# A change to a kernel

A Trainium2 kernel in raw Bass. Each change is traced through the code before it is run; then its result is given, and at the end why.

## The inputs

From the reference program:

~~~python
D_MODEL = 1024
BATCH = 1
SEQ = 1024
DEPTH = 1
DEC_BATCH = 8
DEC_SEQ = 4
PAST_LEN = 256
PAGE_SIZE = 128
W_MIX = D_MODEL
W_A = W_MIX // 4
H_A = 4
DH_A = W_A // H_A
SB_QBLOCK = 128
SB_BIAS_INIT = -6.0
W_B = W_MIX // 4
G_B = 4
DG_B = W_B // G_B
GMLP_CHUNK = 128
W_C = W_MIX // 4
G_C = 4
DG_C = W_C // G_C
POOL_WINDOWS = (2, 4, 8, 16)
POOL_BUF = max(POOL_WINDOWS) - 1
W_D = W_MIX - W_A - W_B - W_C
H_D = 4
DK_D = W_D // H_D
DV_D = W_D // H_D
CONV_K = 4
DELTA_CHUNK = 64
N_MEM = 256
XA_HEADS = 4
XA_DH = D_MODEL // XA_HEADS
N_EXPERTS = 16
N_GROUPS = 4
EXPERTS_PER_GROUP = N_EXPERTS // N_GROUPS
TOP_K = 2
D_EXPERT = 256
ALPHA = (2 * DEPTH) ** 0.25
INIT_BETA = (8 * DEPTH) ** -0.25
LN_EPS = 1e-5
IN_SPLITS = (W_A, W_A, W_A, W_B, W_B, W_C, 3 * W_D, W_D, H_D, H_D)
N_IN = sum(IN_SPLITS)
kernel_name = 'hybrid_sb_gmlp_pool_gdn_moe_step'
~~~

The reference program's inputs, by name, type and shape:

~~~text
x_prompt: float32 [1, 1024, 1024]
x_sample: float32 [8, 4, 1024]
cache_sb_k: float32 [1, 20, 128, 4, 64]
cache_sb_v: float32 [1, 20, 128, 4, 64]
state_pool: float32 [1, 8, 15, 256]
state_conv: float32 [1, 8, 3, 768]
state_delta: float32 [1, 8, 4, 64, 64]
cache_mem_k: float32 [1, 8, 256, 4, 256]
cache_mem_v: float32 [1, 8, 256, 4, 256]
page_table: int32 [8, 2]
mem_prompt: float32 [1, 256, 1024]
ln0_g: float32 [1024]
ln0_b: float32 [1024]
w_in: float32 [1, 1024, 2568]
sb_bias: float32 [1, 4]
gmlp_ln_g: float32 [1, 4, 64]
gmlp_ln_b: float32 [1, 4, 64]
gmlp_ws: float32 [1, 4, 128, 128]
gmlp_bs: float32 [1, 4, 128]
pool_w: float32 [1, 4, 64, 64]
pool_gamma: float32 [1, 256]
conv_w: float32 [1, 4, 768]
dn_a_log: float32 [1, 4]
dn_dt_bias: float32 [1, 4]
dn_norm_g: float32 [1, 64]
w_out: float32 [1, 1024, 1024]
ln1_g: float32 [1, 1024]
ln1_b: float32 [1, 1024]
xa_wq: float32 [1, 1024, 1024]
xa_wk: float32 [1, 1024, 1024]
xa_wv: float32 [1, 1024, 1024]
xa_wo: float32 [1, 1024, 1024]
ln2_g: float32 [1, 1024]
ln2_b: float32 [1, 1024]
w_router: float32 [1024, 16]
router_bias: float32 [16]
ex_wg: float32 [1, 16, 1024, 256]
ex_wu: float32 [1, 16, 1024, 256]
ex_wd: float32 [1, 16, 256, 1024]
ln3_g: float32 [1, 1024]
ln3_b: float32 [1, 1024]
~~~

## The kernel

This version passes the check below. Parts that the changes do not touch are left out, as marked.

~~~python
from contextlib import ExitStack
import numpy as np
import concourse.bass as bass
from concourse import mybir
F32 = mybir.dt.float32
I32 = mybir.dt.int32
R32 = mybir.dt.float32r
ALU = mybir.AluOpType
ACT = mybir.ActivationFunctionType
AX = mybir.AxisListType.X
P = 128
D = 1024
KC = D // P
SEQ = 1024
NT = SEQ // P
DB, DS = 8, 4
NS = DB * DS
TOK = SEQ + NS
TILES = NT + 1
GRP = 3
GT = TOK // GRP
PAGE = 128
NPG = 2
HEADS = 4
# ... lines 25 to 32 left out
MOE_TILES = (2 * TOK - NE) // P + NE
ALPHA = float(2 ** 0.25)
LN_EPS = 1e-5
QA, KA, VA, UB, VB, XC, QKV, ZG, BD = 0, 256, 512, 768, 1024, 1280, 1536, 2304, 2560
# ... lines 37 to 65 left out
def pool_blocks():
# ... lines 67 to 70 left out
    for g, w in enumerate(WINDOWS):
# ... lines 72 to 80 left out
CONST_AT = {k: n * P for n, k in enumerate(CONSTS)}
POOL_AT = {k: n * P for n, k in enumerate(POOL_CONSTS)}
NCONST = len(CONSTS) * P
def route_blocks():
# ... lines 85 to 87 left out
    c = {
# ... lines 89 to 93 left out
        "token": np.where(token < TOK, token, 0),
        "valid": token < TOK,
# ... lines 96 to 102 left out
_INS = ['x_prompt', 'x_sample', 'cache_sb_k', 'cache_sb_v', 'state_pool', 'state_conv', 'state_delta',
        'cache_mem_k', 'cache_mem_v', 'page_table', 'mem_prompt', 'ln0_g', 'ln0_b', 'w_in', 'sb_bias',
# ... lines 105 to 107 left out
_OUTS = [('y_prompt', (1, SEQ, D)), ('y_sample', (DB, DS, D)),
# ... lines 109 to 115 left out
class Chain:
    def __init__(self, eng, sem):
        self.eng, self.sem, self.n = eng, sem, 0
    def __call__(self, ins):
        self.n += 1
        ins.then_inc(self.sem, 1)
        self.eng.wait_ge(self.sem, self.n)
class Ctx:
    pass
def setup(nc, ctx, T, O):
# ... lines 126 to 128 left out
    def sem(name):
        held.append(stack[0].enter_context(nc.semaphore(name)))
        return held[-1]
# ... lines 132 to 140 left out
    c.sem, c.renew_semaphores = sem, renew_semaphores
    c.ps = [ctx.enter_context(nc.psum_tensor(f"bank{b}", [P, 512], F32)) for b in range(8)]
    c.const = ctx.enter_context(nc.sbuf_tensor("const", [P, NCONST], F32))
    c.h = ctx.enter_context(nc.sbuf_tensor("h", [P, TILES, D], F32))
    c.hT = ctx.enter_context(nc.sbuf_tensor("hT", [P, KC, TOK], F32))
    c.small = ctx.enter_context(nc.sbuf_tensor("small", [P, 1024], F32))
    hT_at = nc.sbuf_base - 4 * KC * TOK - 4 * 1024
    AR = 31600
    arena_at = nc.sbuf_base
    c.arena = ctx.enter_context(nc.sbuf_tensor("arena", [P, AR], F32))
    assert nc.sbuf_base == arena_at + 4 * AR, (nc.sbuf_base, arena_at)
    c.at = {}
# ... lines 153 to 157 left out
    def place(**sizes):
        at = sizes.pop("start", 0)
        for k, n in sizes.items():
            assert at + n <= AR, (k, at, n)
            c.at[k] = (at, n)
            at += n
        return at
    def A(k):
        a, n = c.at[k]
        return c.arena[:, a:a + n]
    def rounded(name, key):
        a, n = c.at[key]
        return nc.alloc_sbuf_tensor_at(name, [P, n], R32, offset=arena_at + 4 * a)[:, :]
    c.place, c.A, c.rounded = place, A, rounded
    h_at = hT_at - 4 * TILES * D
    def rounded_in_h(name, at, n):
        return nc.alloc_sbuf_tensor_at(name, [P, n], R32, offset=h_at + 4 * at)[:, :]
    c.rounded_in_h = rounded_in_h
    c.hT_rest = nc.alloc_sbuf_tensor_at("hT_rest", [P, KC * TOK], R32, offset=hT_at)[:, :].rearrange("p (k t) -> p k t", k=KC)
    c.hT_high = nc.alloc_sbuf_tensor_at("hT_high", [P, KC * TOK], R32, offset=hT_at)[:, :].rearrange("p (k t) -> p k t", k=KC)
# ... lines 178 to 211 left out
def stage_entry(c):
    nc, T, O, K = c.nc, c.T, c.O, c.K
    c.free_at = c.place(kT=2 * TOK, vtok=TILES * 256, zT=2 * TOK)
# ... lines 215 to 221 stand in the diff
    vg = c.A("vg").rearrange("p (i n) -> p i n", i=TILES)
    xc = c.A("xc").rearrange("p (i n) -> p i n", i=TILES)
    wt = c.A("wtok").rearrange("p (k n) -> p k n", k=KC)
    ktok = c.A("ktok").rearrange("p (s n) -> p s n", s=2)
    g, b = c.A("lng"), c.A("lnb")
# ... lines 227 to 233 left out
    s = c.sem
    x_in = [s(f"e_x{n}") for n in range(3)]
    h_out = s("e_h")
    w_in, const_in, ln_in = s("e_w"), s("e_const"), s("e_ln")
# ... lines 238 to 242 left out
    w_view = T['w_in'][0].rearrange("(k p) n -> p k n", p=P)
    with nc.Block() as block:
        @block.sync
        def _(sp):
            for i in range(TILES):
                sp.dma_start(h[0:rows(i), i, :], x_tile(T, i)).then_inc(x_in[min(i // 2, 2)], 16)
                if i == 0:
                    sp.dma_start(g, row_bc(T['ln0_g'])).then_inc(ln_in, 16)
                    sp.dma_start(b, row_bc(T['ln0_b'])).then_inc(ln_in, 16)
                if i == 1:
# ... lines 253 to 258 stand in the diff
                sp.wait_ge(kv_out, 2 * i + 2)
                if i < NT:
                    ko = O['sb_k_prompt'][0, 0, i * P:(i + 1) * P].rearrange("t h d -> t (h d)")
                    vo = O['sb_v_prompt'][0, 0, i * P:(i + 1) * P].rearrange("t h d -> t (h d)")
# ... lines 263 to 265 left out
                sp.dma_start(ko, ktok[0:rows(i), i % 2, :]).then_inc(stored[i % 2], 16)
# ... lines 267 to 295 left out
        def _(act):
# ... lines 297 to 301 left out
            def evac(i):
# ... lines 303 to 307 left out
                nc.scalar.copy(ktok[0:r, i % 2, :], ps[2 + 4 * (i % 2)][0:r, 0:256]).then_inc(kv_out, 1)
# ... lines 309 to 339 left out
        def _(pe):
# ... lines 341 to 351 left out
            def project(i):
                r = rows(i)
                pe.wait_ge(hT_ok, 2 * i + 2)
                for bank, col, n, out_sem, free in ((2 + 4 * (i % 2), 0, 512, proj_kv, kv_out),
# ... lines 356 to 362 left out
                    for k in range(KC):
                        last = nc.tensor.matmul(ps[bank][0:r, 0:n], hT[:, k, i * P:i * P + r],
                                                wt[:, k, col:col + n], start=(k == 0), stop=(k == KC - 1))
                    last.then_inc(out_sem, 1)
            def turn_k(i):
# ... lines 368 to 371 left out
                for q in range(2):
                    last = nc.tensor.transpose(ps[5][:, q * r:(q + 1) * r], ktok[0:r, i % 2, q * P:(q + 1) * P],
# ... lines 374 to 376 left out
            pe.wait_ge(w_in, 48)
# ... lines 378 to 384 left out
def stage_features(c):
    nc, T, O, K = c.nc, c.T, c.O, c.K
    KA_ = 5
    c.place(start=c.scratch, ring=2 * KC * P, rhigh=2 * KC * P, glng=256, glnb=256, hTh=KA_ * TOK)
    rview = lambda x: x.rearrange("p (s k n) -> p s k n", s=2, k=KC)
    ring, wlow, whigh = rview(c.A("ring")), rview(c.rounded("f_w_low", "ring")), rview(c.rounded("f_w_high", "rhigh"))
    part = [(c.rounded("f_h_high_a", "hTh").rearrange("p (k t) -> p k t", k=KA_), slice(0, KA_)),
            (c.rounded_in_h("f_h_high_b", 4096, (KC - KA_) * TOK).rearrange("p (k t) -> p k t", k=KC - KA_), slice(KA_, KC))]
# ... lines 393 to 400 left out
    plan = ([(QKV + P * n, qkvT[:, n], "copy") for n in range(6)] + [(ZG + P * n, zT[:, n], "silu") for n in range(2)]
# ... lines 402 to 409 left out
    y = spare[:, 2048:4096].rearrange("p (s t) -> p s t", s=2)
    xs, tail = c.xs, c.tail
    G0 = 4096 + (KC - KA_) * TOK
    c.ws = spare[:, G0:G0 + 512].rearrange("p (g s) -> p g s", g=HEADS)
# ... lines 414 to 420 stand in the diff
    c.gp_in, pw_zero = s("g_load"), s("g_zero")
    cs_in, cw_mm, cw_ok, staged, conv_ok, silu_ok = (s("f_cs"), s("f_cwmm"), s("f_cwok"), s("f_staged"),
                                                            s("f_conv"), s("f_silu"))
    dve_chain, act_chain = s("f_dve"), s("f_act")
    w_view = T['w_in'][0].rearrange("(k p) n -> p k n", p=P)
# ... lines 426 to 429 left out
    with nc.Block() as block:
        @block.sync
        def _(sp):
# ... lines 433 to 439 stand in the diff
                if n == 5:
                    sp.dma_start(c.ws, T['gmlp_ws'][0].rearrange("g t s -> t g s")).then_inc(c.gp_in, 16)
                    sp.dma_start(c.bs[0:1, :], T['gmlp_bs'].rearrange("a g s -> a (g s)")).then_inc(c.gp_in, 16)
# ... lines 443 to 482 left out
        def _(act):
            link = Chain(act, act_chain)
            def conv_silu(n):
                act.wait_ge(conv_ok, n + 1)
                nc.scalar.activation(qkvT[:, n, 0:SEQ], y[:, n % 2, :], ACT.Silu).then_inc(silu_ok, 1)
                nc.scalar.activation(qkvT[:, n, SEQ:TOK].rearrange("p (b t) -> p b t", b=DB), ys[:, n], ACT.Silu).then_inc(silu_ok, 1)
# ... lines 489 to 492 left out
            def round_w(n):
                act.wait_ge(w_in[n % 2], 16 * (n // 2 + 1))
                nc.scalar.copy(whigh[:, n % 2], ring[:, n % 2]).then_inc(wh_ok, 1)
# ... lines 496 to 500 left out
            for n, (_, dst, how) in enumerate(plan):
# ... lines 502 to 527 left out
        def _(dve):
# ... lines 529 to 531 left out
            def low_h(g):
                t = slice(g * GT, (g + 1) * GT)
                for m, (high, ks) in enumerate(part):
                    dve.wait_ge(hh_ok, 2 * g + m + 1)
                    nc.vector.tensor_tensor(hlow[:, ks, t], hT[:, ks, t], high[:, :, t].bitcast(F32), ALU.subtract).then_inc(hl_ok, 1)
            def low_w(n):
                dve.wait_ge(wh_ok, n + 1)
                nc.vector.tensor_tensor(wlow[:, n % 2], ring[:, n % 2], whigh[:, n % 2].bitcast(F32), ALU.subtract).then_inc(wl_ok, 1)
# ... lines 540 to 554 left out
            for n in range(6):
# ... lines 556 to 560 left out
                nc.vector.tensor_copy(xs[:, n, :, 3:7], qkvT[:, n, SEQ:TOK].rearrange("p (b t) -> p b t", b=DB)).then_inc(staged, 1)
                nc.vector.tensor_copy(tail[:, n, :], qkvT[:, n, SEQ - 3:TOK]).then_inc(staged, 1)
# ... lines 563 to 584 left out
def stage_gate_and_pool(c):
    nc, T, O, K = c.nc, c.T, c.O, c.K
    c.place(start=c.scratch, wsT=HEADS * P, wsS=HEADS * NS, bsb=2 * P, bsbS=2 * NS, dT=2 * 256, mix=256, ws4=128)
# ... lines 588 to 595 left out
    c.place(start=c.at["ws4"][0] + 128, bands=len(POOL_CONSTS) * P)
# ... lines 597 to 600 left out
    s = c.sem
# ... lines 602 to 723 left out
def stage_stick_prompt(c):
    nc, K = c.nc, c.K
    c.place(start=c.after_q, qz=2 * 512, bias=512, zb=3 * 512, tmp=2 * 512, sp=3 * 512, att=2 * 512, ssum=3 * 512,
            sb=HEADS)
    def ring(name, n):
        return c.A(name).rearrange("p (s h q) -> p s h q", s=n, h=HEADS)
    qz, zb, tmp, sp_, att, ssum = ring("qz", 2), ring("zb", 3), ring("tmp", 2), ring("sp", 3), ring("att", 2), ring("ssum", 3)
# ... lines 731 to 735 left out
    s = c.sem
# ... lines 737 to 741 left out
    last_of = [max(n for n, x in enumerate(steps) if x[0] == qb) for qb in range(NT)]
    def head4(bank):
        return ps[bank][:, :].rearrange("p (h q) -> p h q", h=HEADS)
    with nc.Block() as block:
        @block.sync
        def _(sp):
# ... lines 748 to 752 left out
            for g in range(DB * NPG):
                page = sp.value_load(ids[0:1, g:g + 1], min_val=0, max_val=n_phys - 1)
                for q, (src, done) in enumerate((('cache_sb_k', c.k_pages_in), ('cache_sb_v', c.v_pages_in))):
# ... lines 756 to 903 left out
def stage_stick_sample(c):
    nc, T, K = c.nc, c.T, c.K
    HQ = HEADS * NS
    c.place(start=c.after_q, kTs=DB * NPG * 256, qzs=HQ, biasS=HQ, sb=HEADS,
# ... lines 908 to 914 left out
    s = c.sem
# ... lines 916 to 922 left out
    with nc.Block() as block:
# ... lines 924 to 927 left out
        def _(pe):
# ... lines 929 to 951 left out
            for pair in range(2):
                last = nc.tensor.matmul(ps[5][0:NS, pair * 64:(pair + 1) * 64], kT[:, pair, SEQ:TOK],
# ... lines 954 to 994 left out
        def _(dve):
# ... lines 996 to 998 left out
            nc.vector.tensor_copy(qzs[0:DH, 0:4:2, :], qT[0:DH, :, SEQ:TOK]).then_inc(q_ok, 1)
            nc.vector.tensor_copy(qzs[DH:P, 1:4:2, :], qT[DH:P, :, SEQ:TOK]).then_inc(q_ok, 1)
# ... lines 1001 to 1028 left out
            for half in range(2):
                q = slice(half * DH, (half + 1) * DH)
                nc.vector.tensor_copy(oT[q, 0:2, SEQ:TOK], ov[q, :, half, :]).then_inc(out_ok, 1)
def stage_delta_inputs(c):
    nc, T, O, K = c.nc, c.T, c.O, c.K
    c.place(start=0, dnorm=1, SQ=2 * TOK)
    c.place(start=c.free_at + 6 * TOK, stp=768, sts=768, rn=3 * GT, rows4=8)
# ... lines 1036 to 1039 left out
    def col():
        return c.new_small(NC).rearrange("p (i h) -> p i h", i=TILES)
    c.beta, c.g, c.log_decay, c.be, c.kgf = col(), col(), col(), col(), col()
    tx, tl = col(), col()
# ... lines 1044 to 1047 left out
    s = c.sem
# ... lines 1049 to 1053 left out
    with nc.Block() as block:
# ... lines 1055 to 1066 left out
        def _(pe):
# ... lines 1068 to 1072 left out
            for q, (a, b) in enumerate((("cum64", "cum4"), ("blk64", "blk4"))):
# ... lines 1074 to 1089 left out
        def _(act):
            link = Chain(act, act_chain)
            nc.scalar.preload_act_table_set(EXPLN)
            for n, (bank, r, dst, w) in enumerate(((1, 3, stp[0:3, 0:512], 512), (2, 3, stp[0:3, 512:768], 256),
# ... lines 1094 to 1153 left out
def stage_delta(c):
    nc, T, O, K = c.nc, c.T, c.O, c.K
    kept = dict(u=256, wT=256, eg=256)
    c.place(start=0, dnorm=1, SQ=2 * TOK, S=2 * P, dS=2 * P, **{f"{k}{u}": n for u in range(2) for k, n in kept.items()})
# ... lines 1158 to 1164 stand in the diff
        return B[k][u].rearrange(h4, h=h)
    odT = c.A("SQ").rearrange("p (c t) -> p c t", c=2)
    S = c.A("S").rearrange("p (c n) -> p c n", c=2)
    dS = c.A("dS").rearrange("p (c n) -> p c n", c=2)
    c.place(start=c.at["kvt0"][0], rsq=2 * TOK, rrn=2 * TOK)
# ... lines 1170 to 1176 stand in the diff
    Sn = c.A("Sn").rearrange("p (h b n) -> p h b n", h=HEADS, b=DB)
    qkvT, zT, oT = c.qkvT, c.zT, c.hT
    ps = c.ps
    LV = {i: ((2, 4, 8, 16, 32) if i < NT else (2,)) for i in range(TILES)}
    groups = [(0, 1), (2, 3), (4, 5), (6, 7), (8,)]
    number, n = {}, 0
    for grp in groups:
# ... lines 1184 to 1188 left out
    s = c.sem
    sx = {k: s("d_" + k) for k in ("zero", "kvt", "kvc", "gcum", "G", "dif", "ddve", "eg", "dexp", "dmask", "kz", "kk", "L",
                                   "intra", "X1", "Xt", "Y1", "Lb", "P", "Pc", "YX", "Y", "scaled", "uw", "uc", "qg",
                                   "vW", "vn", "o", "oc", "S", "dve", "act", "init", "sload", "swS", "swc", "swt",
                                   "svn", "svx", "so", "soc", "sdS", "sSn", "ost", "rs", "rss", "rrn", "rout", "zq", "hin")}
# ... lines 1194 to 1206 left out
    with nc.Block() as block:
        @block.gpsimd
        def _(pool):
            for nm in ("kz", "qz", "kg", "vz"):
                for u in range(2):
# ... lines 1212 to 1217 stand in the diff
                    u = lane(i)
                    pool.wait_ge(sx["dexp"], 2 * i + 2)
                    for q, (nm, m) in enumerate((("DL", low), ("DT", cum))):
# ... lines 1221 to 1232 left out
                        dst = B["Lb"][lane(i)].rearrange("p (s n) -> p s n", s=2)[:, l % 2, :]
                        nc.gpsimd.tensor_tensor(v4(dst, i)[0:r], v4(B["L"][lane(i)], i)[0:r], m, ALU.mult).then_inc(sx["Lb"], 1)
                        pool.wait_ge(sx["Lb"], number[(i, l)])
# ... lines 1236 to 1251 stand in the diff
                    nc.tensor.matmul(bk(i, 0)[:, 0:4 * r], K("ones", r, P), B["gcum"][lane(i)][0:r, 0:4 * r],
                                     start=True, stop=True).then_inc(sx["G"], 1)
                for i in grp:
# ... lines 1255 to 1296 left out
                for i in grp:
                    r = rows(i)
                    pe.wait_ge(sx["scaled"], 4 * i + 4)
# ... lines 1300 to 1304 left out
                    for hd in range(HEADS):
                        q = (hd % 2) * DH
                        last = nc.tensor.matmul(bk(i, 0)[q:q + DH, (hd // 2) * r:(hd // 2 + 1) * r],
                                                B["kbe"][lane(i)][0:r, hd * DH:(hd + 1) * DH], Y[0:r, hd, :],
# ... lines 1309 to 1314 stand in the diff
                        pe.wait_ge(sx["qg"], i + 1)
                        wT, qg = v2(B["wT"][u], i), v2(B["qg"][u], i)
                        vz = V("vz", u)
                        dT = V("DT", u)
                        kg = B["kg"][u].rearrange("p (s n) -> p s n", s=2)
                        for cc in range(2):
                            e = 2 * i + cc
                            if e >= 1:
                                pe.wait_ge(sx["S"], e)
                            for pair in range(2):
                                last = nc.tensor.matmul(bk(i, 0)[:, pair * P:(pair + 1) * P], wT[:, pair, :], S[:, pair, :],
# ... lines 1326 to 1328 left out
                            if e >= 1:
                                pe.wait_ge(sx["oc"], e)
                            out = lambda pair: bk(i, 1)[:, pair * CH:(pair + 1) * CH]
                            for pair in range(2):
                                nc.tensor.matmul(out(pair), S[:, pair, :], qg[:, pair, t], start=(pair == 0), stop=False,
# ... lines 1334 to 1348 left out
                else:
                    i = NT
                    pe.wait_ge(sx["uc"], 2 * i + 2)
# ... lines 1352 to 1354 left out
                    for pair in range(2):
                        for b in range(DB):
                            t = slice(b * DS, (b + 1) * DS)
                            last = nc.tensor.matmul(ps[4][:, pair * NS + b * DS:pair * NS + (b + 1) * DS], SS[:, b, pair, :],
# ... lines 1359 to 1361 left out
                    for pair in range(2):
                        last = nc.tensor.transpose(ps[5][0:NS, pair * P:(pair + 1) * P], wSs[:, pair, :], K("ident"))
# ... lines 1364 to 1366 left out
                    for pair in range(2):
# ... lines 1368 to 1371 left out
                        for b in range(DB):
                            t = slice(b * DS, (b + 1) * DS)
                            last = nc.tensor.matmul(ps[6][:, pair * NS + b * DS:pair * NS + (b + 1) * DS], SS[:, b, pair, :],
                                                    qg[:, pair, t], start=False, stop=(b == DB - 1), skip_group_check=True)
                    last.then_inc(sx["so"], 1)
                    for hd in range(HEADS):
                        bank = (7, 1, 2, 5)[hd]
                        pe.wait_ge(sx["svx"], hd + 1)
                        nc.tensor.matmul(ps[bank][:, :], B["kg"][0][0:NS, (hd // 2) * P:(hd // 2 + 1) * P],
                                         Vx[0:NS, hd].rearrange("p b n -> p (b n)"), start=True, stop=True).then_inc(sx["sdS"], 1)
# ... lines 1382 to 1386 left out
                        pe.wait_ge(sx["rrn"], g + 1)
                    nc.tensor.matmul(bank[:, 0:GT], K("blk64"), c.rsq[:, n, g * GT:(g + 1) * GT], start=True,
                                     stop=True).then_inc(sx["rss"], 1)
        @block.scalar
# ... lines 1391 to 1401 stand in the diff
                    G = v4(bk(i, 0), i)
                    eg = v2(B["eg"][lane(i)], i)
                    for half in range(2):
                        q = slice(half * DH, (half + 1) * DH)
# ... lines 1406 to 1417 left out
                        nc.scalar.copy(B["Pm"][lane(i)][0:r, 0:4 * r], bk(i, 0)[0:r, 0:4 * r]).then_inc(sx["Pc"], 1)
                for i in grp:
                    r = rows(i)
                    act.wait_ge(sx["uw"], i + 1)
# ... lines 1422 to 1427 stand in the diff
                            nc.scalar.copy(odT[:, :, i * P + cc * CH:i * P + (cc + 1) * CH],
                                           bk(i, 1)[:, 0:P].rearrange("p (c t) -> p c t", c=2)).then_inc(sx["oc"], 1)
                else:
                    act.wait_ge(sx["swS"], 1)
                    nc.scalar.copy(wSs, ps[4][:, 0:2 * NS].rearrange("p (c t) -> p c t", c=2)).then_inc(sx["swc"], 1)
                    act.wait_ge(sx["so"], 1)
                    nc.scalar.copy(odT[:, :, SEQ:TOK], ps[6][:, 0:2 * NS].rearrange("p (c t) -> p c t", c=2)).then_inc(sx["oc"], 1)
            act.wait_ge(sx["oc"], 2 * NT + 1)
# ... lines 1436 to 1441 left out
                    link(nc.scalar.activation(t, ps[(0, 3, 4)[g]][:, 0:GT], ACT.Ln, bias=c.eps6, scale=1.0 / DH))
                    nc.scalar.activation(t, t, ACT.Exp, scale=-0.5).then_inc(sx["rrn"], 1)
        @block.vector
# ... lines 1445 to 1456 stand in the diff
                    if i == NT:
                        for nm in ("kz", "qz"):
                            nc.vector.memset(B[nm][0], 0.0).then_inc(sx["zq"], 1)
                        dve.wait_ge(sx["zq"], 2)
                    for nm, ch in (("kz", 2), ("qz", 0)):
                        z = v4(B[nm][u], i)
# ... lines 1463 to 1468 stand in the diff
                    dve.wait_ge(sx["G"], i + 1)
                    gcb = c.log_decay[0:r, i, :].unsqueeze(2).to_broadcast([r, HEADS, r])
                    d = v4(B["gcum"][u], i)[0:r]
# ... lines 1472 to 1475 left out
                for i in grp:
# ... lines 1477 to 1480 left out
                    def by(col):
                        return col[0:r, i, :].unsqueeze(2).to_broadcast([r, HEADS, DH])
                    hd_view = lambda ap: ap.rearrange("p (h d) -> p h d", h=HEADS)
                    nc.vector.tensor_tensor(hd_view(B["vb"][u])[0:r], kv[0:r, 1], by(c.beta), ALU.mult).then_inc(sx["scaled"], 1)
                    nc.vector.tensor_tensor(hd_view(B["kbe"][u])[0:r], kv[0:r, 0], by(c.be), ALU.mult).then_inc(sx["scaled"], 1)
                    kg = B["kg"][u].rearrange("p (s h d) -> p s h d", s=2, h=HEADS)
                    if i < NT:
                        for cc in range(2):
                            q = slice(cc * CH, (cc + 1) * CH)
                            nc.vector.tensor_tensor(kg[q, cc], kv[q, 0], c.kgf[q, i, :].unsqueeze(2).to_broadcast([CH, HEADS, DH]),
                                                    ALU.mult).then_inc(sx["scaled"], 1)
                    else:
                        nc.vector.tensor_tensor(kg[0:r, 0], kv[0:r, 0], by(c.kgf), ALU.mult).then_inc(sx["scaled"], 2)
# ... lines 1494 to 1511 left out
                for l in range(len(LV[grp[0]])):
                    for i in grp:
# ... lines 1514 to 1519 left out
                            dve.wait_ge(sx["X1"], i + 1)
                        nc.vector.tensor_tensor(Y, Y, bk(i, 1)[0:r, 0:4 * r], ALU.subtract).then_inc(sx["Y"], 1)
                        nc.vector.tensor_tensor(X, X, bk(i, 2)[0:r, 0:4 * r], ALU.subtract).then_inc(sx["Y"], 1)
# ... lines 1523 to 1528 stand in the diff
                        eg = v2(B["eg"][u], i)
                        dve.wait_ge(sx["uc"], 2 * i + 2)
                        for cc in range(2):
# ... lines 1532 to 1543 left out
                                                         K("blk64").unsqueeze(1).to_broadcast([P, 2, P]), ALU.mult))
                            for pair in range(2):
                                ins = nc.vector.scalar_tensor_tensor(S[:, pair, :], S[:, pair, :],
                                                                     eg[:, pair, cc * CH + CH - 1:cc * CH + CH], dS[:, pair, :],
# ... lines 1548 to 1556 stand in the diff
                    dve.wait_ge(sx["uc"], 2 * i + 2)
                    for hd in range(HEADS):
                        hh = hd % 2
                        ins = nc.vector.tensor_tensor(V("vz", 0)[0:NS, hd, hh * DH:(hh + 1) * DH],
# ... lines 1561 to 1565 left out
                    for hd in range(HEADS):
                        hh = hd % 2
                        vn = V("vz", 0)[0:NS, hd, hh * DH:(hh + 1) * DH].unsqueeze(1).to_broadcast([NS, DB, DH])
                        nc.vector.tensor_tensor(Vx[0:NS, hd], vn, sel.unsqueeze(2).to_broadcast([NS, DB, DH]),
                                                ALU.mult).then_inc(sx["svx"], 1)
                    eg = v2(B["eg"][0], i)
                    for hd in range(HEADS):
# ... lines 1573 to 1575 left out
                        link(nc.vector.tensor_tensor(Sn[q, hd], SS[q, :, pair, q], gl, ALU.mult))
                        dve.wait_ge(sx["sdS"], hd + 1)
                        bank = (7, 1, 2, 5)[hd]
                        nc.vector.tensor_tensor(Sn[q, hd], ps[bank][q, :].rearrange("p (b n) -> p b n", b=DB), Sn[q, hd],
# ... lines 1580 to 1588 left out
        def _(sp):
            sp.dma_start(c.h[:, 0:NT, :], c.tokens_dram[0:SEQ, :].rearrange("(i p) d -> p i d", p=P)).then_inc(sx["hin"], 16)
            sp.dma_start(c.h[0:NS, NT, :], c.tokens_dram[SEQ:TOK, :]).then_inc(sx["hin"], 16)
            sp.wait_ge(sx["sSn"], 1)
            for hd in range(HEADS):
                q = slice((hd % 2) * DH, (hd % 2 + 1) * DH)
                for b in range(DB):
                    sp.dma_start(SS[q, b, hd // 2, q], T['state_delta'][0, b, hd]).then_inc(sx["sload"], 16)
            for hd in range(HEADS):
                q = slice((hd % 2) * DH, (hd % 2 + 1) * DH)
                sp.dma_start(O['delta_prompt'][0, 0, hd], S[q, hd // 2, q]).then_inc(sx["soc"], 16)
            for hd in range(HEADS):
                q = slice((hd % 2) * DH, (hd % 2 + 1) * DH)
                sp.wait_ge(sx["ost"], hd + 1)
                sp.dma_start(O['delta_sample'][0, :, hd].rearrange("b k v -> k b v"), Sn[q, hd]).then_inc(sx["soc"], 16)
# ... lines 1604 to 1609 left out
def stage_residual(c, tag, src, weight, gain, shift, split):
    nc, T, O, K = c.nc, c.T, c.O, c.K
    c.place(start=c.res_at, rw=KC * D, rwh=KC * D, rg=D, rb=D)
    c.place(start=c.split_at, sh=2 * D, sl=2 * D)
# ... lines 1614 to 1619 left out
    s = lambda n: c.sem(f"{tag}_{n}")
    w_in = [s(f"w{n}") for n in range(4)]
# ... lines 1622 to 1633 left out
    with nc.Block() as block:
        @block.sync
        def _(sp):
            for n in range(4):
                sp.dma_start(piece(w, n), piece(wv, n)).then_inc(w_in[n], 16)
# ... lines 1639 to 1720 left out
        def _(act):
# ... lines 1722 to 1729 left out
            for n in range(4):
                act.wait_ge(w_in[n], 16)
# ... lines 1732 to 1747 left out
def load_query_chunk(c, sp, n):
    ring = c.A("qring").rearrange("p (s k n) -> p s k n", s=4, k=KC)
    wv = c.T['xa_wq'][0].rearrange("(k p) n -> p k n", p=P)
    sp.dma_start(ring[:, n % 4], wv[:, :, n * P:(n + 1) * P]).then_inc(c.q_in[n % 4], 16)
def stage_memory(c):
    nc, T, O, K = c.nc, c.T, c.O, c.K
    c.place(start=0, KT=KC * NMEM, Vm=2 * D, qXT=KC * TOK)
    c.place(start=4096, Km=2 * D, mem=2 * D, memT=KC * NMEM, halves=3 * KC * 512)
# ... lines 1756 to 1761 left out
    s = lambda n: c.sem(f"m_{n}")
    w_in = [s(f"w{n}") for n in range(3)]
    c.place(start=c.at["halves"][0] + 4096, qring=4 * KC * P, qhigh=4 * KC * P)
# ... lines 1765 to 1767 left out
    with nc.Block() as block:
        @block.sync
        def _(sp):
            sp.dma_start(mem, T['mem_prompt'][0].rearrange("(m p) n -> p m n", p=P)).then_inc(mem_in, 16)
            for n in range(4):
# ... lines 1773 to 1775 left out
                sp.dma_start(w[:, n % 3], src[:, :, (n % 2) * 512:(n % 2 + 1) * 512]).then_inc(w_in[n % 3], 16)
# ... lines 1777 to 1779 left out
            for n, (name, t) in enumerate((('mem_k_prompt', Km), ('mem_v_prompt', Vm))):
# ... lines 1781 to 1784 left out
        def _(pe):
# ... lines 1786 to 1795 left out
            for u in range(8):
                half, m = u // 2, u % 2
                pe.wait_ge(w_in[half % 3], 16 * (half // 3 + 1))
# ... lines 1799 to 1822 left out
def stage_queries(c):
    nc, T = c.nc, c.T
    rview = lambda x: x.rearrange("p (s k n) -> p s k n", s=4, k=KC)
    ring, low, high = rview(c.A("qring")), rview(c.rounded("q_w_low", "qring")), rview(c.rounded("q_w_high", "qhigh"))
# ... lines 1827 to 1829 left out
    s = lambda n: c.sem(f"q_{n}")
    w_in, prod, evac, high_ok, low_ok = c.q_in, s("prod"), s("evac"), s("high"), s("low")
    with nc.Block() as block:
# ... lines 1833 to 1851 left out
        def _(dve):
            for n in range(KC):
                dve.wait_ge(high_ok, n + 1)
                nc.vector.tensor_tensor(low[:, n % 4], ring[:, n % 4], high[:, n % 4].bitcast(F32), ALU.subtract).then_inc(low_ok, 1)
        @block.scalar
        def _(act):
            def round_chunk(n):
                act.wait_ge(w_in[n % 4], 16 * (n // 4 + 1))
                nc.scalar.copy(high[:, n % 4], ring[:, n % 4]).then_inc(high_ok, 1)
# ... lines 1861 to 1868 left out
def stage_cross(c):
    nc, T, O, K = c.nc, c.T, c.O, c.K
    c.place(start=4096 + KC * TOK, xp=2 * D, xpT=D, Kb=2 * 2 * D, KTb=2 * 2 * D, Vb=2 * 2 * D, sS=256, xps=256, xpTs=256)
# ... lines 1872 to 1876 left out
    Vh = c.hT.rearrange("p k t -> p (k t)")[:, 0:8 * D].rearrange("p (s m n) -> p s m n", s=4, m=2)
# ... lines 1878 to 1885 left out
    s = lambda n: c.sem(f"x_{n}")
# ... lines 1887 to 1894 left out
    with nc.Block() as block:
# ... lines 1896 to 1909 left out
        def _(pe):
# ... lines 1911 to 1920 left out
            def sample_scores(b):
                pe.wait_ge(kT_ok, 4 * b + 4)
                for m in range(2):
                    for hd in range(HEADS):
                        at = m * P + b * HEADS * DS + hd * DS
                        for dc in range(2):
                            last = nc.tensor.matmul(ps[7][:, at:at + DS], KTb[:, b % 2, 2 * hd + dc, m * P:(m + 1) * P],
# ... lines 1928 to 1984 left out
            for b in range(DB):
                pe.wait_ge(v_in[b % VS], 16 * (b // VS + 1))
                for k in range(KC):
                    at = b * HEADS * DS + (k // 2) * DS
                    for m in range(2):
                        last = nc.tensor.matmul(ps[6][:, k * NS + b * DS:k * NS + (b + 1) * DS],
                                                Vb[b % VS][:, m, k * P:(k + 1) * P], xpTs[:, m * P + at:m * P + at + DS],
# ... lines 1992 to 2029 left out
        def _(dve):
# ... lines 2031 to 2068 left out
            nc.vector.tensor_copy(qXT[:, :, SEQ:TOK], ps[6][:, 0:KC * NS].rearrange("p (k t) -> p k t", k=KC)).then_inc(x_ok, 1)
def expert_slots(c):
    EW = KC * DE
    c.place(start=0, xw=4 * 3 * EW)
    c.xw = c.A("xw").rearrange("p (s n) -> p s n", s=4)
    c.xw_in = [c.sem(f"x_w{u}") for u in range(4)]
def load_expert(c, sp, e):
    EW = KC * DE
    for q, name in enumerate(('ex_wg', 'ex_wu', 'ex_wd')):
        sp.dma_start(c.xw[:, e % 4, q * EW:(q + 1) * EW], c.T[name][0, e].rearrange("(p k) f -> p (k f)", p=P))\
            .then_inc(c.xw_in[e % 4], 16)
def stage_route(c):
# ... lines 2081 to 2083 left out
    c.place(start=3 * 3 * KC * DE, lT=TOK, sel=TE, sc=TE, cmpa=TE * 4, cmpb=TE * 4,
# ... lines 2085 to 2097 left out
    s = lambda n: c.sem(f"r_{n}")
# ... lines 2099 to 2102 left out
    with nc.Block() as block:
        @block.sync
        def _(sp):
# ... lines 2106 to 2108 left out
            sp.dma_start(c.tokens_dram[SEQ:TOK, :], h[0:NS, NT, :]).then_inc(h_out, 16)
# ... lines 2110 to 2124 left out
            nc.tensor.matmul(ps[1][:, 0:TE], K("before"), c.A("mask"), start=True, stop=False)
# ... lines 2126 to 2144 left out
        def _(dve):
# ... lines 2146 to 2192 left out
            for q, m in enumerate((mask0, mask1)):
# ... lines 2194 to 2219 left out
            for q, m in enumerate((mask0, mask1)):
# ... lines 2221 to 2243 left out
def stage_experts(c):
# ... lines 2245 to 2249 left out
    x = free[:, 0:2 * D].rearrange("p (s d) -> p s d", s=2)
    xT = free[:, 2 * D:4 * D].rearrange("p (s k t) -> p s k t", s=2, k=KC)
    y = free[:, 4 * D:6 * D].rearrange("p (s d) -> p s d", s=2)
    sg = free[:, 6 * D:6 * D + 2 * DE].rearrange("p (s f) -> p s f", s=2)
    hid = free[:, 6 * D + 2 * DE:6 * D + 4 * DE].rearrange("p (s f) -> p s f", s=2)
    hidT = free[:, 6 * D + 4 * DE:6 * D + 6 * DE].rearrange("p (s j t) -> p s j t", s=2, j=2)
    ps, h = c.ps, c.h
    s = lambda n: c.sem(f"x{n}")
# ... lines 2258 to 2262 left out
    x_turned, up, sig, hid_ok, hid_turned, hidT_ok, down, scaled = (
        s("xturned"), s("up"), s("sig"), s("hid"), s("hturned"), s("hidT"), s("down"), s("scaled"))
# ... lines 2265 to 2267 left out
    with nc.Block() as block:
# ... lines 2269 to 2287 left out
        def _(pe):
            def expert(t):
                return pe.value_load(c.tile_expert[0:1, bass.ds(t, 1)], min_val=0, max_val=NE - 1)
            def turn_x(j, u):
                t = j * U + u
                pe.wait_ge(x_in[u % 2], 16 * (j * 2 + u // 2 + 1))
                for q in range(2):
                    if not (isinstance(j, int) and t < 1):
                        pe.wait_ge(xT_ok[q], t)
                    for k in range(4):
                        last = nc.tensor.transpose(ps[XT[q]][:, k * P:(k + 1) * P], x[:, u % 2, slice(4 * q + k, D, KC)],
# ... lines 2299 to 2396 left out
        def _(dve):
# ... lines 2398 to 2403 left out
            def finish(t, j2, u, first):
# ... lines 2405 to 2407 left out
                nc.vector.tensor_copy(y[:, u % 2, 512:D], ps[DNB[1]][:, :]).then_inc(y_ok[1], 1)
# ... lines 2409 to 2415 left out
            nc.vector.tensor_scalar(h[:, 0:NT, :], h[:, 0:NT, :], ALPHA, None, ALU.mult).then_inc(scaled, 1)
            nc.vector.tensor_scalar(h[0:NS, NT, :], h[0:NS, NT, :], ALPHA, None, ALU.mult).then_inc(scaled, 1)
# ... lines 2418 to 2425 left out
def stage_combine(c):
    nc, T, O = c.nc, c.T, c.O
    S = 6
    c.place(start=0, z=S * D, cg=D, cb=D)
    z = c.A("z").rearrange("p (s d) -> p s d", s=S)
    g, b = c.A("cg"), c.A("cb")
    h = c.h
    s = lambda n: c.sem(f"c_{n}")
    z_in = [s(f"z{n}") for n in range(S)]
    ln_in, summed, stats, scaled, gained, normed, stored, dve_chain, act_chain = (
        s("ln"), s("summed"), s("stats"), s("scaled"), s("gained"), s("normed"), s("stored"), s("dve"), s("act"))
    with nc.Block() as block:
# ... lines 2438 to 2447 left out
        def _(gp):
            def gather(n):
                i, q = n // 2, n % 2
                if n >= S:
                    gp.wait_ge(summed, n - S + 1)
                r = rows(i)
                gp.indirect_dma_start(z[0:r, n % S, :], None, c.rows_dram.rearrange("s p d -> (s p) d"),
                                      bass.IndirectOffsetOnAxis(ap=c.slot[0:r, q * TILES + i:q * TILES + i + 1], axis=0))\
                    .then_inc(z_in[n % S], 16)
            for n in range(S):
                gather(n)
            gp.wait_ge(ln_in, 32)
            for i in range(TILES):
                for n in (S + 2 * i, S + 2 * i + 1):
# ... lines 2462 to 2467 left out
        def _(dve):
            link = Chain(dve, dve_chain)
            def sum_up(i):
                r = rows(i)
                for q in range(2):
                    n = 2 * i + q
                    dve.wait_ge(z_in[n % S], 16 * (n // S + 1))
                    if q == 1:
                        dve.wait_ge(summed, n)
                    nc.vector.scalar_tensor_tensor(h[0:r, i, :], z[0:r, n % S, :], c.gate[0:r, q * TILES + i:q * TILES + i + 1],
                                                   h[0:r, i, :], ALU.mult, ALU.add).then_inc(summed, 1)
                dve.wait_ge(summed, 2 * i + 2)
                if i >= 2:
                    dve.wait_ge(scaled, i - 1)
                ln_stats(nc, link, h, i, c.st[:, i % 2, :], c.mv[:, i % 2, :]).then_inc(stats, 1)
            def gain(i):
                r = rows(i)
                dve.wait_ge(scaled, i + 1)
# ... lines 2486 to 2494 left out
        def _(act):
            link = Chain(act, act_chain)
            nc.scalar.preload_act_table_set(EXPLN)
            for i in range(TILES):
# ... lines 2499 to 2504 left out
                nc.scalar.activation(h[0:r, i, :], h[0:r, i, :], ACT.Identity, bias=off[0:r, :], scale=rstd[0:r, :]).then_inc(scaled, 1)
def build(nc, T, O):
    with ExitStack() as ctx:
        c = setup(nc, ctx, T, O)
        c.tokens_dram = nc.dram_tensor("tokens", (TOK, D), F32, kind="Internal").ap()
        c.rows_dram = nc.dram_tensor("expert_rows", (MOE_TILES, P, D), F32, kind="Internal").ap()
# ... lines 2511 to 2519 left out
        c.res_at, c.split_at = 0, 2 * KC * D + 2 * D
        c.place(start=23144, hTl=KC * TOK)
# ... lines 2522 to 2526 left out
        c.res_at, c.split_at = 4096 + KC * TOK, 0
        c.place(start=c.res_at + 2 * KC * D + 2 * D, wr=KC * NE, rbias=NE, tab=NROUTE)
        c.renew_semaphores()
        c.route_in = c.sem("route_in")
# ... lines 2531 to 2555 left out
~~~

## The check

Each version is built for the chip and then run in the instruction-level simulator with its race detector on. The run must end, and the outputs must be finite and agree with the reference within bounds. A version can fail by a data race, a semaphore race, a deadlock, NaN or inf, wrong values, a read of memory that it has not written, or a refusal by the build. The simulator fills memory that was never written with NaN and refuses most reads of bytes that still belong to an earlier tile. The race detector takes semaphore waits and drains, with what follows from them, as order. Queue order serves between TensorE's matmuls and transposes, except in the row-tile case below; on another engine it does not order a compute instruction's write after an earlier compute instruction's read, whatever the distance. It also counts as data races, when nothing orders them, two engines on one PSUM bank and 32-partition quadrant, reads included; two matmuls from different row tiles of one tiling mode into one bank and quadrant; and two Pool instructions in which different Q7 cores both read or both write the same 16 partitions, the cores being counted from each operand's start partition. A wait on an engine's compute instruction covers its earlier compute instructions. Most reads of SBUF or PSUM bytes last written under another tensor's name are refused, padding included.

## Change 1, to the kernel above

~~~diff
--- before.py
+++ after.py
@@ -215,7 +215,8 @@
     c.after_q = c.place(start=c.free_at, qkvT=6 * TOK, qT=2 * TOK)
     at = c.place(start=c.after_q, vg=TILES * 256, xc=TILES * 256, uT=2 * TOK)
     c.place(start=c.free_at, wtok=KC * 1032)
-    c.place(start=at, lng=D, lnb=D, ktok=2 * 256)
+    c.place(start=at, ring=2 * KC * P, lng=D, lnb=D, ktok=2 * 256)
+    c.f_w_in = [c.sem(f"f_w{n}") for n in range(2)]
     c.scratch = at
     kT = c.A("kT").rearrange("p (c t) -> p c t", c=2)
     vtok = c.A("vtok").rearrange("p (i n) -> p i n", i=TILES)
@@ -253,6 +254,9 @@
                     sp.dma_start(wt[:, :, 0:512], w_view[:, :, KA:KA + 512]).then_inc(w_in, 16)
                     sp.dma_start(wt[:, :, 512:1024], w_view[:, :, VB:VB + 512]).then_inc(w_in, 16)
                     sp.dma_start(wt[:, :, 1024:1032], w_view[:, :, BD:BD + 8]).then_inc(w_in, 16)
+            for n in range(2):
+                sp.dma_start(c.A("ring").rearrange("p (s k n) -> p s k n", s=2, k=KC)[:, n],
+                             w_view[:, :, QKV + P * n:QKV + P * (n + 1)]).then_inc(c.f_w_in[n], 16)
             for i in range(TILES):
                 sp.wait_ge(normed, i + 1)
                 sp.dma_start(c.tokens_dram[i * P:i * P + rows(i), :], h[0:rows(i), i, :]).then_inc(h_out, 16)
@@ -414,7 +418,7 @@
     c.bs, c.prev, c.gam = spare[:, G0 + 512:G0 + 1024], spare[:, G0 + 1024:G0 + 1280], spare[:, G0 + 1280:G0 + 1282]
     c.pw = spare[:, G0 + 1282:G0 + 1538].rearrange("p (c s) -> p c s", c=2)
     s = c.sem
-    w_in = [s(f"f_w{n}") for n in range(2)]
+    w_in = c.f_w_in
     hh_ok, hl_ok, wh_ok, wl_ok = s("f_hh"), s("f_hl"), s("f_wh"), s("f_wl")
     ln_in, product, evacuated = s("f_ln"), s("f_prod"), s("f_evac")
     stats, rstd_ok, normed, stored = s("f_stats"), s("f_rstd"), s("f_normed"), s("f_stored")
@@ -433,7 +437,7 @@
             for n, (col, _, _) in enumerate(plan):
                 if n >= 2:
                     sp.wait_ge(product, GRP * (n - 1))
-                sp.dma_start(ring[:, n % 2], w_view[:, :, col:col + P]).then_inc(w_in[n % 2], 16)
+                    sp.dma_start(ring[:, n % 2], w_view[:, :, col:col + P]).then_inc(w_in[n % 2], 16)
                 if n == 1:
                     sp.dma_start(cs[0:24, :], T['state_conv'][0].rearrange("b t n -> (b t) n")).then_inc(cs_in, 16)
                     sp.dma_start(cs[24:28, :], T['conv_w'][0]).then_inc(cs_in, 16)
@@ -1158,7 +1162,7 @@
     lane_sizes = dict(kvt=512, gcum=512, DL=512, DT=512, kz=512, qz=512, L=512, Lb=1024, X=512, Y=512, Pm=512,
                       vb=256, kbe=256, kg=512, qg=256, vz=512)
     sizes = {f"{k}{u}": n for u in range(2) for k, n in lane_sizes.items()}
-    c.place(start=c.free_at + 6 * TOK, **sizes)
+    lanes_end = c.place(start=c.free_at + 6 * TOK, **sizes)
     h4 = "p (h t) -> p h t"
     B = {k: [c.A(f"{k}{u}") for u in range(2)] for k in {**lane_sizes, **kept}}
     def V(k, u, h=HEADS):
@@ -1170,7 +1174,8 @@
     c.rsq = c.A("rsq").rearrange("p (n t) -> p n t", n=2)
     c.rrn = c.A("rrn").rearrange("p (n t) -> p n t", n=2)
     a1 = c.at["kvt1"][0]
-    c.place(start=a1, SS=DB * 2 * P, wSs=2 * NS, Vx=HEADS * 512, Sn=HEADS * 512)
+    c.place(start=lanes_end, SS=DB * 2 * P)
+    c.place(start=a1, wSs=2 * NS, Vx=HEADS * 512, Sn=HEADS * 512)
     SS = c.A("SS").rearrange("p (b c n) -> p b c n", b=DB, c=2)
     wSs = c.A("wSs").rearrange("p (c t) -> p c t", c=2)
     Vx = c.A("Vx").rearrange("p (h b n) -> p h b n", h=HEADS, b=DB)
@@ -1212,6 +1217,8 @@
                     nc.gpsimd.memset(B[nm][u], 0.0).then_inc(sx["zero"], 1)
             nc.gpsimd.memset(c.A("S"), 0.0).then_inc(sx["zero"], 1)
             pool.wait_ge(sx["zero"], 9)
+            nc.gpsimd.memset(c.A("SS"), 0.0).then_inc(sx["sSn"], 1)
+            pool.wait_ge(sx["sSn"], 1)
             for grp in groups:
                 for i in grp:
                     r, (cum, low) = dims(i)
@@ -1236,16 +1243,17 @@
         @block.tensor
         def _(pe):
             pe.wait_ge(sx["zero"], 9)
-            for gi, grp in enumerate(groups):
+            def turn_kv(grp):
                 for i in grp:
                     r = rows(i)
-                    if gi >= 1:
-                        pe.wait_ge(sx["uc"], 2 * (grp[0] - 1))
-                        pe.wait_ge(sx["S"], 2 * grp[0])
-                        pe.wait_ge(sx["oc"], 2 * grp[0])
                     for n in range(4):
                         last = nc.tensor.transpose(bk(i, 3)[0:r, n * P:(n + 1) * P], qkvT[:, 2 + n, tok(i)], K("ident"))
                     last.then_inc(sx["kvt"], 1)
+            turn_kv(groups[0])
+            for gi, grp in enumerate(groups):
+                if gi >= 1:
+                    pe.wait_ge(sx["S"], 2 * grp[0])
+                    pe.wait_ge(sx["oc"], 2 * grp[0])
                 for i in grp:
                     r = rows(i)
                     pe.wait_ge(sx["gcum"], i + 1)
@@ -1309,6 +1317,8 @@
                                                 start=True, stop=True)
                     last.then_inc(sx["uw"], 1)
                 if grp[0] < NT:
+                    pe.wait_ge(sx["uc"], 2 * grp[0] + 4)
+                    turn_kv(groups[gi + 1])
                     for i in grp:
                         u = lane(i)
                         pe.wait_ge(sx["uc"], 2 * i + 2)
@@ -1391,11 +1401,15 @@
         def _(act):
             link = Chain(act, sx["act"])
             nc.scalar.preload_act_table_set(EXPLN)
-            for gi, grp in enumerate(groups):
+            def copy_kv(grp):
                 for i in grp:
                     r = rows(i)
                     act.wait_ge(sx["kvt"], i + 1)
+                    if i >= 2:
+                        act.wait_ge(sx["scaled"], 4 * (i - 1))
                     nc.scalar.copy(B["kvt"][lane(i)][0:r, :], bk(i, 3)[0:r, :]).then_inc(sx["kvc"], 1)
+            copy_kv(groups[0])
+            for gi, grp in enumerate(groups):
                 for i in grp:
                     r, _ = dims(i)
                     act.wait_ge(sx["ddve"], 2 * i + 2)
@@ -1422,6 +1436,7 @@
                     nc.scalar.copy(B["u"][lane(i)][0:r, :], bk(i, 3)[0:r, 0:256]).then_inc(sx["uc"], 1)
                     nc.scalar.copy(B["wT"][lane(i)][:, 0:2 * r], bk(i, 0)[:, 0:2 * r]).then_inc(sx["uc"], 1)
                 if grp[0] < NT:
+                    copy_kv(groups[gi + 1])
                     for i in grp:
                         for cc in range(2):
                             act.wait_ge(sx["o"], 2 * i + cc + 1)
@@ -1445,12 +1460,10 @@
         def _(dve):
             link = Chain(dve, sx["dve"])
             dve.wait_ge(sx["zero"], 9)
-            for gi, grp in enumerate(groups):
+            def prepare(grp):
                 for i in grp:
                     r, (cum, low) = dims(i)
                     u = lane(i)
-                    if gi >= 1:
-                        dve.wait_ge(sx["o"], 2 * grp[0])
                     gb = c.g[0:r, i, :].unsqueeze(2).to_broadcast([r, HEADS, r])
                     nc.vector.tensor_tensor(v4(B["gcum"][u], i)[0:r], cum.unsqueeze(1).to_broadcast([r, HEADS, r]), gb,
                                             ALU.mult).then_inc(sx["gcum"], 1)
@@ -1463,6 +1476,10 @@
                         for half in range(2):
                             q = slice(half * DH, (half + 1) * DH)
                             nc.vector.tensor_copy(z[q, half:4:2, :], qkvT[q, ch:ch + 2, tok(i)]).then_inc(sx["kz"], 1)
+            prepare(groups[0])
+            for gi, grp in enumerate(groups):
+                if gi >= 1:
+                    dve.wait_ge(sx["o"], 2 * grp[0])
                 for i in grp:
                     r = rows(i)
                     u = lane(i)
@@ -1523,6 +1540,7 @@
                         if l + 1 < len(LV[i]):
                             dve.wait_ge(sx["Y"], 2 * number[(i, l)])
                 if grp[0] < NT:
+                    prepare(groups[gi + 1])
                     for i in grp:
                         u = lane(i)
                         r = P
@@ -1548,9 +1566,6 @@
                                                                      ALU.mult, ALU.add)
                                 link(ins) if pair == 0 else ins.then_inc(sx["S"], 1)
                             dve.wait_ge(sx["S"], e + 1)
-                    if grp[0] == NT - 2:
-                        dve.wait_ge(sx["o"], 2 * NT)
-                        nc.vector.memset(c.A("SS"), 0.0).then_inc(sx["sSn"], 1)
                 else:
                     i = NT
                     dve.wait_ge(sx["swt"], 1)
~~~

### Trace

1. The hunks in order.
   - Entry layout: `ring` of 2048 words goes in front of `lng`, `lnb`, `ktok`, and two semaphores `c.f_w_in` are created.
   - Entry SP: two DMAs of w_in columns into `ring`.
   - Features: `w_in` becomes `c.f_w_in`, and the ring DMA is issued only for n >= 2.
   - Delta layout: `SS` moves to `lanes_end`; `wSs`, `Vx`, `Sn` start at `kvt1`.
   - Pool: it now clears `SS` and increments `sSn`.
   - PE: `turn_kv` (bank slot 3, `kvt`) runs one group ahead.
   - ACT: `copy_kv` runs one group ahead, with a `scaled` wait.
   - DVE: `prepare` (`gcum`, `kz`, `qz`) runs one group ahead, and the `o` wait moves behind it.
   - DVE: the old block with `wait_ge(sx["o"], 2 * NT)`, the `SS` memset and the `sSn` increment is removed.

2. Entry space. `free_at` = 2112 + 2304 + 2112 = 6528 and `after_q` = 6528 + 6336 + 2112 = 14976. `at` = 14976 + 2304 + 2304 + 2112 = 21696. `ring` takes 21696..23744, `lng`/`lnb` run to 25792 and `ktok` to 26304, under 31600. `wtok` ends at 6528 + 8256 = 14784, clear of the ring. Features places `ring` at `c.scratch` = 21696, the same words, and both views belong to `arena`, so the name matches too.

3. Ring semaphores. Chunks 0 and 1 raise `f_w0` and `f_w1` to 16 from the entry. `round_w(0)` and `round_w(1)` wait for 16. Chunk 2 is issued after `product` >= 3 and brings `f_w0` to 32, which `16 * (n // 2 + 1)` asks for. The n == 1 branch for `cs` is still outside the n >= 2 test. Whether a renewal of semaphores stands between the two stages is in the lines left out of `build`; nothing printed shows one.

4. Delta space. One lane is 10 * 512 + 1024 + 256 * 3 + 512 * 2 = 7936 words. Two lanes from 12864 end at 28736, and `SS` of 2048 ends at 30784, within 31600. `kvt1` is at 20800, so `wSs` is 20800..20864, `Vx` reaches 22912 and `Sn` 24960. All three overlay lane 1 only, and they are written in the branch for tile 8. By then DVE has passed `o` >= 16, so tile 7 no longer needs `DT1`, `kz1` or `qz1`. `SS` now overlaps no lane.

5. `turn_kv` ahead: can it overwrite a bank still being read? For group (0,1) PE waits `uc` >= 4, which covers both copies of each tile out of `bk(i, 3)` and `bk(i, 0)`. For (6,7) it waits for 16 and transposes tile 8. Whether the recurrence also uses slot 3 lies in lines left out (1334 to 1348).

6. `copy_kv` ahead: tile 2 waits `scaled` >= 4, so tile 0's four scaled products have read `kvt0`; tile 3 waits for 8; tile 8 waits for 28, covering tile 6. Besides `scaled`, ACT needs only `kvt` here, which PE raises after `uc`, already incremented by ACT. No cycle forms. `prepare(groups[gi + 1])` needs no later result either. It rewrites `kz`, `qz` and `gcum` after DVE has waited for the last level's matmuls; for `kz` and `qz`, TensorE completes these after the earlier score matmuls in program order.

7. `SS` contents. Pool waits `zero` >= 9, clears `SS` and increments `sSn`. SP waits `sSn` >= 1 before its 32 `SS` loads, so the loads follow the clear. This use of the semaphore holds.

8. The removed DVE block carried more than the clear. It stood after the recurrence loop of group (6,7), whose every step ends in `dve.wait_ge(sx["S"], e + 1)`, up to e = 15. So the old `sSn` increment also meant that `S` was final. Who relied on this? SP's printed stream, from `def _(sp)` at line 1589 to 1603 with no gap, reads: two loads of `c.h`, `sp.wait_ge(sx["sSn"], 1)`, the `SS` loads, then `sp.dma_start(O['delta_prompt'][0, 0, hd], S[q, hd // 2, q])` for four heads.

9. Is there another wait before those four stores? None: the first `ost` wait comes after them, and the `SS` loads only increment `sload` without SP waiting for it. The new Pool increment follows the clear of `S` (`zero` >= 9), so the read is not of unwritten bytes. But DVE then writes `S` with `scalar_tensor_tensor(S[:, pair, :], S[:, pair, :], ...)` at e = 0..15. Nothing orders the stores against any of these sixteen pairs of writes.

10. Could queue timing save it? The DMA page of the Trainium skill names the completion semaphore as the ordering available, and the waits of an issuing engine come before dispatch. SP holds no wait on `sx["S"]`, and DVE has no visible wait on `soc` before it writes `S`. The pair is unordered in both directions. The stored state would probably also be zeros or a partial state, but the detector meets the unordered access first.

11. Weighing. The layout, ring prefetch, and group-ahead work in `turn_kv`, `copy_kv` and `prepare` mostly close on printed lines; slot 3 in the recurrence and a semaphore renewal stay unseen. The `S` store has lost its only order on every schedule, with SP's lines complete. The forecast is a data race between the `delta_prompt` DMA reads of `S` and the DVE updates of `S`; wrong values would be its consequence.

Verdict before the run: it fails with a data race (chance of passing: 3 in 100).

### Result

The version failed with a data race.

~~~text
RaceCondition: Single-core race (core 0)
WRITE(arena) without proper synchronization with prior op READ(arena) that updates d_soc to 16, but this WRITE only waited on d_soc >= 0. The prior op is SDMA packets on HWDGE queue of SP (qSPDynamicHW) engines 0,1,2,3,4,5,6,7,8,9,10,11,12,13,14,15 (#160 on engine 0).
Prior Instruction I-7061 :  SP DMACopy out=[dt.float32@out_delta_prompt_dram_set:[[64, 64], [1, 64]]] in=[dt.float32@arena_set+2113:[[31600, 64], [1, 64]]] queue=qSPDynamicHW mode=Copy oob_is_err=True cce_op=AluOpType.bypass single_packet=False ant_dge_precooked=False  update:S[d_soc]+=16
Current Instruction I-6435 : DVE TensorScalarPtr wait:S[d_dve]>=9 out=[dt.float32@arena_set+2113:[[31600, 128], [1, 128]]] in=[dt.float32@arena_set+2113:[[31600, 128], [1, 128]], dt.float32@arena_set+3200:[[31600, 128], [1, 1]], dt.float32@arena_set+2369:[[31600, 128], [1, 128]]] op0=AluOpType.mult reverse0=False op1=AluOpType.add reverse1=False apply_transpose=False is_tensor_scalar_addr=False is_scalar_tensor_tensor=True is_tensor_tensor_scan=False negate_second_output=False  update:S[d_dve]++1
~~~

## Trying a fix

Steps 8 to 10 found this. The prior I-7061 is the SP store of `delta_prompt` raising `d_soc`; the current I-6435 is the DVE update of `S`, at word 2113 in both. The stores need `sx["S"]` at `2 * NT`, after the `SS` loads, keeping their prefetch.

~~~diff
--- before.py
+++ after.py
@@ -1610,4 +1610,5 @@
                 for b in range(DB):
                     sp.dma_start(SS[q, b, hd // 2, q], T['state_delta'][0, b, hd]).then_inc(sx["sload"], 16)
+            sp.wait_ge(sx["S"], 2 * NT)
             for hd in range(HEADS):
                 q = slice((hd % 2) * DH, (hd % 2 + 1) * DH)
~~~

`sx["S"]` reaches 16 when step e = 15 finishes, so all updates of `S` precede the four stores. The `SS` loads are issued before the wait, and no step of the recurrence needs a later SP instruction, so no cycle forms. The first race may have hidden a second fault in the group-ahead work, chiefly slot 3 in the left-out recurrence lines; the rest closes on printed lines. Chance of passing: 83 in 100.

The patched version passed the check.

The run confirms that the wait closes the race and that the check finds no second fault; the patched version was not run on a chip. It cures the fault: the stores now wait for the final `S`, and the early `SS` clear and loads stay. Nothing of the change is given up. "the rest closes on printed lines" is too strong: the last uses of `kz`, `qz` and `gcum` rest on left-out lines too.

## Why change 1 failed

The deciding rule is in the Trainium skill's overview: engines run in parallel unless a semaphore orders them. Before the change, DVE raised `sSn` after the recurrence of the last pair of full tiles, so SP's one wait covered both the clear of `SS` and the final `S`. A chip would be harmed too: the store could save zeros or a partial state in `delta_prompt` (not run).

The trace in hindsight. The forecast was right. Steps 8 and 9 decided it, and both hold. The message confirms step 10's doubt about DVE and `soc`. Steps 3, 5 and 6 rested partly on left-out lines: a semaphore renewal, slot 3 in the recurrence, and the last uses of `kz`, `qz` and `gcum`. The pass of the patched version settles these for the checker, since it differs by one wait only. The wrong values that step 11 calls a consequence were not seen in a run.

To carry over. When a semaphore increment moves to an earlier place or to another engine, list everything its old position implied, then check each later access of the waiting queue, DMA stores included, against that list.
